# A change to a kernel

A Trainium2 kernel in raw Bass. Each change is traced through the code before it is run; then its result is given, and at the end why.

## The inputs

From the reference program:

~~~python
D_MODEL = 2048
BATCH = 1
SEQ = 256
DEPTH = 1
EPS = 1e-6
NEG_INF = -1e30
FORCE = 1e9
ROPE_THETA = 500000.0
Q_BLOCK = 128
MLA_HEADS = 16
MLA_NOPE = 128
MLA_ROPE = 64
MLA_QK = MLA_NOPE + MLA_ROPE
MLA_V = 128
MLA_Q_RANK = 512
MLA_KV_RANK = 512
NSA_HEADS = 16
NSA_GROUPS = 4
NSA_HPG = NSA_HEADS // NSA_GROUPS
NSA_DK = 192
NSA_DV = 128
NSA_ROPE = NSA_DK // 4
CMP_LEN = 32
CMP_STRIDE = 16
CMP_HIDDEN_K = 4 * NSA_DK
CMP_HIDDEN_V = 4 * NSA_DV
SLC_LEN = 64
SLC_TOPK = 16
WINDOW = 512
SLC_Q_CHUNK = 32
N_BRANCHES = 2
D_FF = -(-8 * D_MODEL // (3 * 256)) * 256
IN_SIZES = (
    MLA_Q_RANK, MLA_KV_RANK, MLA_ROPE,
    NSA_HEADS * NSA_DK,
    NSA_GROUPS * NSA_DK, NSA_GROUPS * NSA_DV,
    NSA_GROUPS * NSA_DK, NSA_GROUPS * NSA_DV,
    NSA_GROUPS * NSA_DK, NSA_GROUPS * NSA_DV,
    NSA_HEADS * 3,
    N_BRANCHES * D_MODEL,
)
D_IN = sum(IN_SIZES)
kernel_name = "hybrid_mla_nsa_gated_swiglu"
~~~

The reference program's inputs, by name, type and shape:

~~~text
x: float32 [1, 256, 2048]
attn_norm_g: float32 [1, 2048]
w_in: float32 [1, 2048, 12144]
mla_q_lat_g: float32 [1, 512]
mla_kv_lat_g: float32 [1, 512]
mla_w_uq: float32 [1, 512, 3072]
mla_w_uk: float32 [1, 512, 2048]
mla_w_uv: float32 [1, 512, 2048]
mla_q_norm_g: float32 [1, 192]
mla_k_norm_g: float32 [1, 192]
nsa_q_norm_g: float32 [1, 192]
nsa_k_norm_g: float32 [1, 3, 192]
cmp_pe_k: float32 [1, 32, 192]
cmp_pe_v: float32 [1, 32, 128]
cmp_k_w1: float32 [1, 6144, 768]
cmp_k_b1: float32 [1, 768]
cmp_k_w2: float32 [1, 768, 192]
cmp_k_b2: float32 [1, 192]
cmp_v_w1: float32 [1, 4096, 512]
cmp_v_b1: float32 [1, 512]
cmp_v_w2: float32 [1, 512, 128]
cmp_v_b2: float32 [1, 128]
w_proj_mla: float32 [1, 2048, 2048]
w_proj_nsa: float32 [1, 2048, 2048]
w_out: float32 [1, 2048, 2048]
ffn_norm_g: float32 [1, 2048]
w_ffn_gate: float32 [1, 2048, 5632]
w_ffn_up: float32 [1, 2048, 5632]
w_ffn_down: float32 [1, 5632, 2048]
~~~

## The kernel

This version passes the check below. Parts that the changes do not touch are left out, as marked.

~~~python
from contextlib import ExitStack, nullcontext
import concourse.bass as bass
from concourse import mybir
F32 = mybir.dt.float32
F32R = mybir.dt.float32r
BF16 = mybir.dt.bfloat16
ALU = mybir.AluOpType
ACT = mybir.ActivationFunctionType
AXX = mybir.AxisListType.X
P = 128
D = 2048
SEQ = 256
TT = SEQ // P
KD = D // P
EPS = 1e-6
HEADS, GROUPS = 16, 4
HPG = HEADS // GROUPS
DK, DV = 192, 128
RANK = 512
MLA_NOPE, MLA_ROT, NSA_ROT = 128, 64, 48
CMP_LEN, CMP_STRIDE = 32, 16
NCMP = (SEQ - CMP_LEN) // CMP_STRIDE + 1
CROWS = GROUPS * NCMP
HID_K, HID_V = 4 * DK, 4 * DV
HALF = DK // 2
D_FF = -(-8 * D // (3 * 256)) * 256
KF = D_FF // P
N = 512
NT = D // N
FT = D_FF // N
# ... lines 31 to 34 left out
O_Q = O_KR + MLA_ROT
O_KC = O_Q + HEADS * DK
# ... lines 37 to 47 left out
NCONST, NFIRST = 22, 5
class Step:
    def __init__(self, kind, kinds=(), bank=None, which=None, tile=None, pair=None, slot=None, job=None, lo=None, hi=None,
                 weight=None, col=None, lhs=None, chunk=None, m=None, width=None, rows=None, step=0, start=0,
                 first=False, last=False, off=None, w=None, c0=None, c1=None, h=None):
        self.kind, self.kinds, self.bank, self.which, self.tile, self.pair = kind, kinds, bank, which, tile, pair
        self.slot, self.job, self.lo, self.hi, self.h = slot, job, lo, hi, h
        self.weight, self.col, self.lhs, self.chunk, self.m, self.width, self.rows = weight, col, lhs, chunk, m, width, rows
        self.step, self.start, self.first, self.last = step, start, first, last
        self.off, self.w, self.c0, self.c1 = off, w, c0, c1
        self.base, self.per, self.ahead = {}, {}, None
class Phase:
    def __init__(self, steps, times=1):
        self.steps, self.times = steps, times
# ... lines 62 to 80 left out
def count(s, i, kind, more=0):
    n, per = s.base.get(kind, 0) + more, s.per.get(kind, 0)
    return i * per + n if per else n
def wait(eng, sem, value):
    if isinstance(value, int) and value <= 0:
        return
    eng.wait_ge(sem, value)
def tile_units(out, weight, col, lhs, chunks, width, per_unit, rows=P, k0=0, **about):
    steps = []
    for c in range(0, chunks, per_unit):
        m = min(per_unit, chunks - c)
        steps.append(Step("unit", ("unit",), bank=out, weight=weight, col=col, lhs=lhs, chunk=k0 + c, m=m,
                          width=width, rows=rows, first=c == 0, last=c + m == chunks, **about))
    return steps
def weave(units, extras):
    steps = []
    for k, u in enumerate(units):
        steps.append(u)
        steps += extras.get(k, [])
    for k in sorted(extras):
        if k >= len(units):
            steps += extras[k]
    return steps
def done(bank, what, **about):
    return Step("done_" + what, ("tile" + bank,), bank=bank, **about)
# ... lines 106 to 111 left out
def turn_heads(which, a, b, before=0):
# ... lines 113 to 128 left out
    return extras
def merge_extras(*many):
    out = {}
    for e in many:
        for k, v in e.items():
# ... lines 134 to 171 stand in the diff
    u += tile_units("B", "mla_w_uv", 0, "ckv", 4, N, 2, step=N)
    u += tile_units("A", "w_in", O_GM, "x", KD, N, 2, step=N)
    ex = {1: [done("A", "mla_k"), k_sq("mla")],
          2: [k_scale("mla")],
          3: [done("B", "mla_q", h=0), q_sq("mla", 0)],
# ... lines 177 to 181 left out
    u = tile_units("A", "ks_kw", 0, "x", KD, 2 * DK, 2, step=DK)
    u += tile_units("B", "vs_vw", 0, "x", KD, 2 * DV, 4, step=DV)
    u += tile_units("A", "w_in", O_Q, "x", KD, 2 * DK, 2, step=4 * DK)
    u += tile_units("B", "w_in", O_Q + 2 * DK, "x", KD, 2 * DK, 2, step=4 * DK)
    u += tile_units("A", "w_proj_mla", 0, "om", KD, N, 2, step=N)
    ex = {7: [done("A", "nsa_k"), k_sq("nsa")],
# ... lines 188 to 196 left out
    def merged(back):
        u = tile_units("A", "w_in", O_GM + D, "x", KD, N, 2, step=N, start=0 if not back else N)
        u += tile_units("B", "w_proj_nsa", 0, "on", KD, N, 2, step=N, start=0 if not back else N)
        ex = {7: [done("A", "gate_n")], 15: [Step("done_y_n", ("tileB", "merged"), bank="B", tile=back)]}
# ... lines 201 to 207 left out
    for n in range(NT):
        bank = "AB"[n % 2]
        what, t = ("turn_h", n - 1) if n else ("turn_merged", NT - 1)
        ex = {k + 1: [Step(what, ("fill", "sfill"), pair=k, tile=t)] for k in range(2)}
        g += weave(tile_units(bank, "w_out", n * N, "m", KD, N, 2), ex) + [done(bank, "h", tile=n)]
    phases.append(Phase(g))
    def ffn(back):
        u = tile_units("A", "w_ffn_gate", 0, "x", KD, N, 2, step=N, start=N if back else 0)
        u += tile_units("B", "w_ffn_up", 0, "x", KD, N, 2, step=N, start=N if back else 0)
        ex = {7: [Step("done_ff_gate", ("tileA", "ff"), bank="A")], 15: [done("B", "ff_up")]}
# ... lines 218 to 228 left out
        bank = "AB"[n % 2]
        u = tile_units(bank, "w_ffn_down", n * N, "ff", KF, N, 2)
        ex = {2: [Step("turn_ff", ("fill", "sfill"), pair=0, tile=FT - 1)], 3: [Step("turn_ff", ("fill", "sfill"), pair=1, tile=FT - 1)]} if n == 0 else {}
# ... lines 232 to 234 left out
def build(nc, A, out):
    PH = schedule()
    with ExitStack() as ctx:
        def sem(name):
            return ctx.enter_context(nc.semaphore(name))
# ... lines 240 to 247 left out
        def sb(name, shape, dt=F32):
# ... lines 249 to 257 left out
        rot = sb("rot", [P, 4, 128])
        ident = sb("ident", [P, P])
        identb = sb("identb", [P, P], BF16)
        maskb = sb("maskb", [P, P], BF16)
        cmaskb = sb("cmaskb", [P, TT, GROUPS, CROWS], BF16)
        cos_n = sb("cos_n", [P, TT, NSA_ROT // 2])
        sin_n = sb("sin_n", [P, TT, NSA_ROT // 2])
        cos_c = sb("cos_c", [CROWS, NSA_ROT // 2])
        sin_c = sb("sin_c", [CROWS, NSA_ROT // 2])
        g_head = sb("g_head", [P, 6, DK])
# ... lines 268 to 281 left out
        x_sb = over("x_sb", [P, TT, D], F32, 16)
        rows_sb = over("rows_sb", [2 * KD, P], F32, 32)
        pe_k_sb = over("pe_k_sb", [CMP_LEN, DK], F32, 32.5)
        pe_v_sb = over("pe_v_sb", [CMP_LEN, DV], F32, 33.25)
        fk = [over(f"fk_{p}", [HALF, 2 * CMP_LEN, CROWS], F32R, 16 + 15 * k) for k, p in enumerate(("hi", "lo"))]
        fv = [over(f"fv_{p}", [P, CMP_LEN, CROWS], F32R, 46 + 7.5 * k) for k, p in enumerate(("hi", "lo"))]
        lat = over("lat", [P, TT, 2, RANK], F32, 61)
        kv = over("kv", [P, TT, 1280], F32, 69)
        kc_turned = over("kc_turned", [HALF, GROUPS, 2, SEQ], F32, 79)
        vc_turned = over("vc_turned", [P, GROUPS, SEQ], F32, 87)
        flat = over("flat", [P, CMP_LEN, CROWS], F32, 91)
        g_lat = over("g_lat", [P, 2, RANK], F32, 98.5)
        cos_m = over("cos_m", [P, TT, MLA_ROT // 2], F32, 102.5)
        sin_m = over("sin_m", [P, TT, MLA_ROT // 2], F32, 102.75)
        peT_k = over("peT_k", [HALF, 2, CMP_LEN], F32, 103)
        peT_v = over("peT_v", [P, CMP_LEN], F32, 103.25)
        hid = over("hid", [CROWS, HID_K + HID_V], F32, 69)
        hid_a = over("hid_a", [CROWS, HID_K + HID_V], F32, 74)
        b1 = over("b1", [CROWS, HID_K + HID_V], F32, 79)
        hT = [over(f"hT_{p}", [P, 10, CROWS], F32R, 84 + 2.5 * k) for k, p in enumerate(("hi", "lo"))]
        kc = over("kc", [CROWS, DK], F32, 89)
# ... lines 303 to 320 left out
        S, TP, OP, QT = ps[4], ps[5], ps[6], ps[7]
        rx, hrx, msx = small[:, 0:2], small[:, 2:4], small[:, 4:6]
        ms, rs = small[:, 8:24], small[:, 24:40]
        mhalf = small[:, 40:56]
        mx, nm, sm, rc = small[:, 56:59], small[:, 59:62], small[:, 62:65], small[:, 65:68]
        hss, rh, rh2 = small[:, 72:80], small[:, 80:82], small[:, 82:84]
# ... lines 327 to 332 left out
        const = sem("const")
        const0 = sem("const0")
        bias_in = sem("bias_in")
        x_in = [sem(f"x_in{q}") for q in range(NT)]
        xt_in = sem("xt_in")
        ready = sem("ready")
        loaded = [sem(f"loaded{k}") for k in range(RING)]
        hi_made, split, used = sem("hi_made"), sem("split"), sem("used")
# ... lines 341 to 347 stand in the diff
        turned, pt_out, valued, o_hi, o_free = sem("turned"), sem("pt_out"), sem("valued"), sem("o_hi"), sem("o_free")
        act_tmp, dve_tmp = {}, {}
        acted = {k: sem("acted_" + k) for k in ("hidden_k", "hidden_v", "gate_m", "gate_n", "ff", "krg")}
        made = {k: sem("made_" + k) for k in ("hidden_k", "hidden_v", "cmp_k", "cmp_v", "merged", "h", "ff", "gates", "arg_k", "arg_v")}
        cmp_normed = sem("cmp_normed")
        h_rstd = sem("h_rstd")
        h_ms, h_pow, cmp_rstd = sem("h_ms"), sem("h_pow"), sem("cmp_rstd")
        out_ready, stored = sem("out_ready"), sem("stored")
# ... lines 356 to 365 left out
        def pieces(u, i, k):
            r0, r1 = u.chunk * u.rows, (u.chunk + u.m) * u.rows
            step = u.step
            dst = raw[0:u.rows, k, 0:u.m * u.width].rearrange("p (c n) -> p c n", c=u.m)
            def src(name, col, width):
# ... lines 371 to 390 left out
        def halves(u):
            b = BANK[u.bank]
            if u.lhs == "fk":
                return [(0, 0, 512, b[0]), (0, 512, HID_K, b[1])]
# ... lines 395 to 407 stand in the diff
                    sp.dma_start(dst, src).then_inc(loaded[k], 16)
        for n, ph in enumerate(PH):
            us = [s for s in ph.steps if s.kind == "unit"]
            nxt = []
# ... lines 412 to 431 left out
        def split_hi(act, s, i, more, rows, n):
            k = slot_of(s, more)
            act.wait_ge(loaded[k], load_count(s, i, more))
            wait(act, used, count(s, i, "unit", more + 1 - RING))
            nc.scalar.activation(whi[0:rows, k, 0:n], raw[0:rows, k, 0:n], ACT.Copy).then_inc(hi_made, 1)
        def split_lo(dve, s, i, more, rows, n):
            k = slot_of(s, more)
            wait(dve, hi_made, count(s, i, "unit", more + 1))
            nc.vector.tensor_tensor(wlo[0:rows, k, 0:n], raw[0:rows, k, 0:n], whi[0:rows, k, 0:n].bitcast(F32),
                                    ALU.subtract).then_inc(split, 1)
        FB = [QT, TP, S, OP]
        PAIRED = ("turn_merged", "turn_h", "turn_ff")
        def bank_of_queries(s):
# ... lines 445 to 450 stand in the diff
            b = [(0, P, 0), (P, 3 * P, 1)]
            return b + [(3 * P, 3 * P + CROWS, s.job % 2)] if s.which == "nsa" else b
        def order(s):
            if s.which == "mla":
                return (0, 1)
# ... lines 456 to 480 stand in the diff
                wait(act, filled, count(s, i, "fill", 1))
                for c in range(src.shape[1]):
                    kw = {"scale": gain[:, c:c + 1]} if gain is not None else {}
                    ins = copy(hi[:, c, :], src[:, c, :], **kw)
                ins.then_inc(fill_hi, 1)
            first = True
            for s, i in walk(act, PH):
                k = s.kind
                if k == "unit":
                    if first:
                        for m in range(AHEAD):
                            split_hi(act, s, i, m, P, SLOT)
                        first = False
                    if s.ahead:
                        split_hi(act, s, i, AHEAD, *s.ahead)
                elif k == "turn_x":
                    f = FB[s.bank][:, :].rearrange("p (c n) -> p c n", c=2)
                    act.wait_ge(fill_out, 1)
# ... lines 499 to 510 stand in the diff
                                                   ACT.Tanh, scale=hrx[:, t:t + 1])
                    ins.then_inc(free[s.bank], 1)
                elif k == "done_lat":
                    act.wait_ge(used, count(s, i, "unit"))
                    for t in range(TT):
                        ins = copy(lat[:, t, s.which, :], BANK[s.bank][t][:, :], scale=rx[:, t:t + 1])
                    ins.then_inc(free[s.bank], 1)
                elif k == "turn_kc":
                    wait(act, filled, count(s, i, "fill", 1))
                    copy(kc_turned[:, s.slot, :, :].rearrange("p c n -> p (c n)"), QT[0:HALF, :]).then_inc(fill_out, 1)
# ... lines 521 to 541 stand in the diff
                    copy(hT[0][:, s.c0:s.c1, :], QT[:, 0:n * CROWS].rearrange("p (c n) -> p c n", c=n)).then_inc(fill_hi, 1)
                elif k == "turn_cmp":
                    wait(act, filled, count(s, i, "fill", 1))
                    copy(kcT[:], QT[0:HALF, 0:2 * CROWS].rearrange("p (c n) -> p c n", c=2)).then_inc(fill_out, 1)
                elif k == "done_mla_k":
                    act.wait_ge(used, count(s, i, "unit"))
                    for t in range(TT):
                        ins = copy(qk_m[:, t, 4:8, 0:MLA_NOPE], BANK[s.bank][t][:, :].rearrange("p (h n) -> p h n", h=HPG))
                    ins.then_inc(free[s.bank], 1)
                elif k == "done_mla_q":
                    act.wait_ge(used, count(s, i, "unit"))
                    for t in range(TT):
                        ins = copy(qk_m[:, t, s.h:s.h + 2, :], BANK[s.bank][t][:, 0:2 * DK].rearrange("p (h n) -> p h n", h=2))
                    ins.then_inc(free[s.bank], 1)
                elif k == "done_mla_v":
                    act.wait_ge(used, count(s, i, "unit"))
# ... lines 558 to 560 left out
                elif k in ("done_nsa_k", "done_nsa_q"):
                    act.wait_ge(used, count(s, i, "unit"))
                    h0 = 4 if k == "done_nsa_k" else s.h
                    for t in range(TT):
                        ins = copy(qk_n[:, t, h0:h0 + 2, :], BANK[s.bank][t][:, 0:2 * DK].rearrange("p (h n) -> p h n", h=2),
                                   scale=rx[:, t:t + 1])
                    ins.then_inc(free[s.bank], 1)
                elif k == "done_nsa_v":
                    act.wait_ge(used, count(s, i, "unit"))
                    for t in range(TT):
                        ins = copy(v_n[:, t, :, :], BANK[s.bank][t][:, 0:2 * DV].rearrange("p (h n) -> p h n", h=2),
                                   scale=rx[:, t:t + 1])
# ... lines 573 to 608 left out
                elif k == "turn_merged":
                    hi = mT[0]
# ... lines 611 to 633 left out
                elif k == "done_down":
                    act.wait_ge(free[s.bank], count(s, i, "tile" + s.bank, 1))
                    cols = slice(s.tile * N, (s.tile + 1) * N)
                    act.dma_start(out.rearrange("(t p) n -> p t n", p=P)[:, :, cols], h[:, :, cols]).then_inc(stored, 16)
            act.wait_ge(stored, 16 * NT)
        @block.vector
        def _(dve):
            def fence():
                nc.vector.drain()
            def turn_split(s, i, src, hi, lo, gain=None):
                wait(dve, fill_hi, count(s, i, "sfill", 1))
# ... lines 645 to 650 left out
                ins.then_inc(fill_out, 1)
            def square_sum(x, acc, j):
                wide = not isinstance(j, int)
                nc.vector.tensor_tensor_reduce(j if wide else junk[0:x.shape[0], j, 0:x.shape[1]], x, x, 1.0, 0.0, ALU.mult, ALU.add, acc)
                if wide:
# ... lines 656 to 668 stand in the diff
                if k == "unit":
                    if first:
                        for m in range(AHEAD):
                            split_lo(dve, s, i, m, P, SLOT)
                        first = False
                    if s.ahead:
                        split_lo(dve, s, i, AHEAD, *s.ahead)
                elif k == "setup":
                    dve.wait_ge(filled, 1)
                    nc.vector.tensor_copy(gcols[:], QT[:, 0:2 * KD])
                    nc.vector.tensor_copy(peT_k[:], QT[0:HALF, 32:96].rearrange("p (c n) -> p c n", c=2))
                    nc.vector.tensor_copy(peT_v[:], QT[:, 96:128]).then_inc(fill_out, 1)
                elif k == "turn_x":
# ... lines 682 to 691 stand in the diff
                    fence()
                    gv = gsig.rearrange("p (t h b) -> p t h b", t=TT, b=3)
                    for j in range(2):
# ... lines 695 to 703 stand in the diff
                    else:
                        c = int(s.which[1])
                        src, pe = kc_turned[:, :, c, :], peT_k[:, c, :]
                    for half in range(2):
                        a = src[:, :, half * CMP_STRIDE:half * CMP_STRIDE + NCMP * CMP_STRIDE].rearrange("p g (b l) -> p l g b", l=CMP_STRIDE)
                        l0 = half * CMP_STRIDE
                        ins = nc.vector.tensor_tensor(flat[0:n, l0:l0 + CMP_STRIDE, :].rearrange("p l (g b) -> p l g b", g=GROUPS), a,
# ... lines 711 to 722 stand in the diff
                    for t in range(TT):
                        square_sum(lat[:, t, s.which, :], ms[:, t:t + 1], rot[:].rearrange("p a n -> p (a n)"))
# ... lines 725 to 732 stand in the diff
                    ins.then_inc(scaled, 1)
                elif k == "turn_lat":
# ... lines 735 to 743 stand in the diff
                        w = min(512, n - o)
                        ins = nc.vector.tensor_tensor(hid[:, c0 + o:c0 + o + w], BANK[s.bank][b][0:CROWS, 0:w], b1[:, c0 + o:c0 + o + w], ALU.add)
                    ins.then_inc(free[s.bank], 1)
                    fence()
                    nc.vector.tensor_tensor(a, x, x, ALU.mult)
# ... lines 749 to 759 stand in the diff
                    wait(dve, fill_hi, count(s, i, "sfill", 1))
                    nc.vector.tensor_tensor(hT[1][:, s.c0:s.c1, :], QT[:, 0:n * CROWS].rearrange("p (c n) -> p c n", c=n),
                                            hT[0][:, s.c0:s.c1, :].bitcast(F32), ALU.subtract).then_inc(fill_out, 1)
                elif k == "done_cmp_k":
# ... lines 764 to 778 stand in the diff
                    x1, x2 = kc[:, 0:hw], kc[:, hw:2 * hw]
                    t = [rot[0:CROWS, 2, 32 * q:32 * q + hw] for q in range(4)]
                    for q, (xx, cs) in enumerate(((x1, cos_c), (x2, sin_c), (x2, cos_c), (x1, sin_c))):
                        nc.vector.tensor_tensor(t[q], xx, cs[:], ALU.mult)
                    fence()
                    nc.vector.tensor_tensor(x1, t[0], t[1], ALU.subtract)
                    nc.vector.tensor_tensor(x2, t[2], t[3], ALU.add).then_inc(cmp_normed, 1)
                    fence()
                elif k == "gains":
                    dve.wait_ge(const, 16 * (NCONST - NFIRST))
# ... lines 789 to 792 left out
                    def rotation(table, cos, sin, g, start, hw):
                        for n, (cs, g0) in enumerate(((cos, start), (sin, start + hw), (cos, start + hw), (sin, start))):
                            nc.vector.tensor_tensor(table[:, n, :, :], cs[:], g_head[:, g, g0:g0 + hw].unsqueeze(1).to_broadcast([P, TT, hw]), ALU.mult)
                    with_query(1, 0, slice(MLA_NOPE, DK), slice(0, MLA_NOPE))
                    for kg in (3, 4, 5):
                        with_query(kg, 2, slice(0, NSA_ROT), slice(NSA_ROT, DK))
# ... lines 799 to 804 stand in the diff
                    fence()
                    nc.vector.tensor_tensor(kr[:], kr[:], g_head[:, 1, MLA_NOPE:DK].unsqueeze(1).to_broadcast([P, TT, MLA_ROT]), ALU.mult)
                    fence()
                    x1, x2 = kr[:, :, 0:hw], kr[:, :, hw:2 * hw]
                    q4 = [junk[:, q, 0:TT * hw].rearrange("p (t n) -> p t n", t=TT) for q in range(4)]
# ... lines 810 to 815 left out
                elif k == "k_sq":
                    X = head_view(s.which)[0]
                    dve.wait_ge(free["A"], count(s, i, "tileA"))
# ... lines 819 to 829 left out
                elif k == "k_scale":
                    X = head_view(s.which)[0]
# ... lines 832 to 840 left out
                elif k == "q_sq":
                    X = head_view(s.which)[0]
# ... lines 843 to 936 left out
                        ins = nc.vector.scalar_tensor_tensor(out=ft[:, t, :], in0=ft[:, t, :], scalar=1.0, in1=BANK["A"][t][:, :],
                                                             op0=ALU.add, op1=ALU.mult)
# ... lines 939 to 943 left out
                        ins = nc.vector.scalar_tensor_tensor(out=ft[:, t, :], in0=ft[:, t, :], scalar=hs2[:, t:t + 1], in1=BANK["B"][t][:, :],
                                                             op0=ALU.mult, op1=ALU.mult)
# ... lines 946 to 956 left out
        def _(pool):
            def fence():
                nc.gpsimd.drain()
            def rsqrt(dst, src, n, rows=P):
                return nc.gpsimd.tensor_tensor(dst, src, mhalf[0:rows, 0:n], ALU.pow)
            def rotate(X, h0, start, hw, tables, before):
# ... lines 963 to 971 left out
                nc.gpsimd.tensor_tensor(x2, t[2], t[3], ALU.add).then_inc(roped, 1)
# ... lines 973 to 975 left out
            pool.wait_ge(ms_x, 1)
            rsqrt(rx, msx, TT).then_inc(x_rstd, 1)
            pool.wait_ge(const, 16 * (NCONST - NFIRST))
            for s, i in walk(pool, PH):
                k = s.kind
                if k == "lat_a":
                    pool.wait_ge(ms_ready, count(s, i, "ms", 1))
# ... lines 983 to 989 stand in the diff
                elif k == "k_sq":
                    n = TT * (HPG if s.which == "mla" else 2)
                    pool.wait_ge(ms_ready, count(s, i, "ms", 1))
                    rsqrt(rs[:, 0:n], ms[:, 0:n], n).then_inc(rstd_ready, 1)
# ... lines 994 to 1000 left out
                elif k == "k_scale" and s.which == "nsa":
                    pool.wait_ge(scaled, count(s, i, "scale", 1))
                    rotate(qk_n, 4, 0, NSA_ROT // 2, (cos_n[:], sin_n[:], cos_n[:], sin_n[:]), None)
                elif k == "q_sq":
                    X, _, tables, start, hw = head_view(s.which)
                    b = bank_of_queries(s)
                    pool.wait_ge(free[b], count(s, i, "tile" + b))
# ... lines 1008 to 1016 left out
        def _(pe):
# ... lines 1018 to 1024 left out
            for s, i in walk(pe, PH):
                k = s.kind
                if k in PAIRED:
                    pe.wait_ge(fill_out, count(s, i, "fill", -1))
                elif "fill" in s.kinds and k not in ("setup", "turn_x"):
                    pe.wait_ge(fill_out, count(s, i, "fill"))
# ... lines 1031 to 1044 stand in the diff
                    pe.wait_ge(split, count(s, i, "unit", 1))
                    sl = slot_of(s)
                    outs = halves(s)
                    M_ = CROWS if s.lhs in ("fk", "fv", "hk", "hv") else P
                    for c in range(s.m):
                        first, last = s.first and c == 0, s.last and c == s.m - 1
                        for t, c0, c1, bank in outs:
                            dst = bank[0:M_, 0:c1 - c0]
# ... lines 1053 to 1057 left out
                    ins.then_inc(used, 1)
                elif k == "setup":
                    pe.wait_ge(const0, 16 * NFIRST)
# ... lines 1061 to 1091 left out
                elif k == "turn_heads":
                    X = head_view(s.which)[0]
# ... lines 1094 to 1154 left out
                    pe.wait_ge(free["B"], count(s, i, "tileB"))
# ... lines 1156 to 1177 left out
    c["cos_c"], c["sin_c"] = tables(np.tile(end, GROUPS), NSA_ROT)
# ... lines 1179 to 1197 left out
~~~

## The check

Each version is built for the chip and then run in the instruction-level simulator with its race detector on. The run must end, and the outputs must be finite and agree with the reference within bounds. A version can fail by a data race, a semaphore race, a deadlock, NaN or inf, wrong values, a read of memory that it has not written, or a refusal by the build. The simulator fills memory that was never written with NaN and refuses most reads of bytes that still belong to an earlier tile. The race detector takes semaphore waits and drains, with what follows from them, as order. Queue order serves between TensorE's matmuls and transposes, except in the row-tile case below; on another engine it does not order a compute instruction's write after an earlier compute instruction's read, whatever the distance. It also counts as data races, when nothing orders them, two engines on one PSUM bank and 32-partition quadrant, reads included; two matmuls from different row tiles of one tiling mode into one bank and quadrant; and two Pool instructions in which different Q7 cores both read or both write the same 16 partitions, the cores being counted from each operand's start partition. A wait on an engine's compute instruction covers its earlier compute instructions. Most reads of SBUF or PSUM bytes last written under another tensor's name are refused, padding included.

## Change 1, to the kernel above

~~~diff
--- before.py
+++ after.py
@@ -134,38 +134,49 @@
             out.setdefault(k, []).extend(v)
     return out
 def schedule():
-    phases = [Phase([Step("setup", ("fill",))] +
-                    [Step("turn_x", ("fill", "sfill"), pair=c, bank=c % 4) for c in range(KD // 2)])]
-    b = tile_units("A", "w_in", O_KC, "x", KD, N, 2) + [done("A", "kv", off=0, w=N)]
-    b += tile_units("B", "w_in", O_KC + N, "x", KD, N, 2) + [done("B", "kv", off=N, w=N)]
+    def turn_x(c):
+        return Step("turn_x", ("fill", "sfill"), pair=c, bank=c % 4)
+    first = tile_units("A", "w_in", O_KC, "x", KD, N, 2)
+    for c, u in enumerate(first):
+        u.pair = c
+    ex = {c: [turn_x(c + 2)] for c in range(KD // 2 - 2)}
+    for q in range(NT):
+        ex[q + NT] = ex.get(q + NT, []) + [Step("x_squares", tile=q)]
+    b = [Step("setup", ("fill",)), turn_x(0), turn_x(1)] + weave(first, ex)
+    b += weave(tile_units("B", "w_in", O_KC + N, "x", KD, N, 2),
+               {0: [Step("x_ms")], 2: [done("A", "kv", off=0, w=N)], 3: [Step("gains")]}) + [done("B", "kv", off=N, w=N)]
     b += tile_units("A", "w_in", O_KC + 2 * N, "x", KD, 256, 4) + [done("A", "kv", off=2 * N, w=256)]
-    krg = tile_units("B", "kr_gates", 0, "x", KD, MLA_ROT + 3 * HEADS, 8)
-    b += krg + [done("B", "krg")]
-    cq = tile_units("A", "w_in", 0, "x", KD, N, 2)
-    b += weave(cq, {0: [Step("turn_kc", ("fill",), slot=0)], 1: [Step("turn_kc", ("fill",), slot=1)],
-                    2: [Step("turn_kc", ("fill",), slot=2), Step("turn_vc", ("fill",), slot=0)],
-                    3: [Step("turn_vc", ("fill",), slot=1), Step("flat", ("flat",), which="v")], 4: [Step("turn_kc", ("fill",), slot=3)],
-                    5: [Step("flat", ("flat",), which="k0")], 6: [Step("flat", ("flat",), which="k1")]})
+    b += tile_units("B", "kr_gates", 0, "x", KD, MLA_ROT + 3 * HEADS, 8) + [done("B", "krg")]
+    def flat(which):
+        return [[Step("flat_make", ("flat_make",), which=which)], [Step("flat_hi", ("flat_hi",), which=which)],
+                [Step("flat_lo", ("flat_lo",), which=which)]]
+    def turned(kind, slot):
+        return [Step("turn_" + kind, ("fill",), slot=slot)]
+    k0, k1, v = flat("k0"), flat("k1"), flat("v")
+    b += weave(tile_units("A", "w_in", 0, "x", KD, N, 2),
+               {0: turned("kc", 0), 1: turned("kc", 1), 2: turned("kc", 2), 3: turned("kc", 3) + k0[0], 4: k0[1],
+                5: k0[2] + k1[0], 6: k1[1] + turned("vc", 0), 7: k1[2] + turned("vc", 1)})
     b += [done("A", "lat", which=0)]
-    phases.append(Phase(b))
+    def lat_turn(which, pair):
+        return [Step("turn_lat", ("fill", "sfill"), which=which, pair=pair)]
+    fk = tile_units("B", "cmp_k_w1", 0, "fk", CMP_LEN * 2, HID_K, 1, rows=HALF)
+    ckv = tile_units("A", "w_in", RANK, "x", KD, N, 2)
+    ex = {4: [Step("lat_a", ("ms",), which=0)], 7: [Step("lat_b", ("scale",), which=0)], 10: lat_turn(0, 0), 12: lat_turn(0, 1),
+          14: v[0], 17: v[1], 20: v[2], 24: [Step("load_b")], 26: [Step("shared_key")]}
+    for n in range(5):
+        ex.setdefault(12 + 10 * n, []).append(ckv[n])
+    b += weave(fk, ex)
     fv = tile_units("B", "cmp_v_w1", 0, "fv", CMP_LEN, HID_V, 2)
-    c = weave(fv, {1: [Step("gains")], 2: [Step("lat_a", ("ms",), which=0)], 5: [Step("lat_b", ("scale",), which=0)],
-                   8: [Step("turn_lat", ("fill", "sfill"), which=0, pair=0)], 10: [Step("turn_lat", ("fill", "sfill"), which=0, pair=1)],
-                   12: [Step("load_b")]})
-    fk = tile_units("A", "cmp_k_w1", 0, "fk", CMP_LEN * 2, HID_K, 1, rows=HALF)
-    c += weave(fk, {0: [done("B", "hidden_v")],
-                    20: [Step("turn_hidden", ("fill", "sfill"), c0=6, c1=10)]})
-    ckv = tile_units("B", "w_in", RANK, "x", KD, N, 2)
+    w2k = tile_units("A", "cmp_k_w2", 0, "hk", HID_K // P, DK, 3)
     w2v = tile_units("A", "cmp_v_w2", 0, "hv", HID_V // P, DV, 4)
-    w2k = tile_units("A", "cmp_k_w2", 0, "hk", HID_K // P, DK, 3)
-    c += weave(ckv, {0: [done("A", "hidden_k")], 1: w2v + [done("A", "cmp_v")],
-                     4: [Step("turn_hidden", ("fill", "sfill"), c0=0, c1=4)], 5: [Step("turn_hidden", ("fill", "sfill"), c0=4, c1=6)],
-                     6: w2k + [done("A", "cmp_k")],
-                     7: [done("B", "lat", which=1), Step("cmp_norm", ("cmp_norm",)), Step("lat_a", ("ms",), which=1),
-                         Step("lat_b", ("scale",), which=1),
-                         Step("turn_lat", ("fill", "sfill"), which=1, pair=0), Step("turn_lat", ("fill", "sfill"), which=1, pair=1),
-                         Step("turn_cmp", ("fill",))]})
-    phases.append(Phase(c))
+    b += [done("B", "hidden_k"), ckv[5], Step("tanh", which="k")]
+    b += weave(fv, {0: [ckv[6]], 1: [Step("gelu", which="k")], 2: [ckv[7], done("A", "lat", which=1)],
+                    3: [Step("turn_hidden", ("fill", "sfill"), c0=0, c1=4)], 4: [Step("turn_hidden", ("fill", "sfill"), c0=4, c1=6)],
+                    5: [Step("lat_a", ("ms",), which=1)], 6: w2k + [done("A", "cmp_k")], 7: [Step("lat_b", ("scale",), which=1)],
+                    8: [Step("cmp_norm", ("cmp_norm",))], 9: lat_turn(1, 0), 10: lat_turn(1, 1), 12: [Step("turn_cmp", ("fill",))]})
+    b += [done("B", "hidden_v"), Step("tanh", which="v"), Step("gelu", which="v"), Step("turn_hidden", ("fill", "sfill"), c0=6, c1=10)]
+    b += w2v + [done("A", "cmp_v")]
+    phases = [Phase(b)]
     u = tile_units("A", "mla_w_uk", 0, "ckv", 4, N, 2, step=N)
     u += tile_units("B", "mla_w_uq", 0, "cq", 4, 2 * DK, 2, step=4 * DK)
     u += tile_units("A", "mla_w_uq", 2 * DK, "cq", 4, 2 * DK, 2, step=4 * DK)
@@ -341,7 +352,7 @@
         free = {"A": sem("freeA"), "B": sem("freeB")}
         filled, fill_hi, fill_out = sem("filled"), sem("fill_hi"), sem("fill_out")
         ms_ready, rstd_ready, scaled, roped = sem("ms_ready"), sem("rstd_ready"), sem("scaled"), sem("roped")
-        x_rstd = sem("x_rstd")
+        x_rstd, half_rstd = sem("x_rstd"), sem("half_rstd")
         ms_x = sem("ms_x")
         flat_made, flat_hi, flat_out = sem("flat_made"), sem("flat_hi"), sem("flat_out")
         scored, negmax, exped, probs = sem("scored"), sem("negmax"), sem("exped"), sem("probs_ready")
@@ -395,13 +406,34 @@
             if u.lhs in ("fv", "hk", "hv"):
                 return [(0, 0, u.width, b[0])]
             return [(t, 0, u.width, b[t]) for t in range(TT)]
+        consts = (
+            (rows_sb[0:KD, :], A["attn_norm_g"].rearrange("(c p) -> c p", p=P)),
+            (rows_sb[KD:2 * KD, :], A["ffn_norm_g"].rearrange("(c p) -> c p", p=P)),
+            (pe_k_sb[:], A["cmp_pe_k"]), (pe_v_sb[:], A["cmp_pe_v"]), (ident[:], A["ident"]),
+            (identb[:], A["identb"]), (maskb[:], A["maskb"]),
+            (cmaskb[:], A["cmaskb"].rearrange("(t p) g c -> p t g c", p=P)),
+            (cos_m[:], A["cos_m"].rearrange("(t p) c -> p t c", p=P)), (sin_m[:], A["sin_m"].rearrange("(t p) c -> p t c", p=P)),
+            (cos_n[:], A["cos_n"].rearrange("(t p) c -> p t c", p=P)), (sin_n[:], A["sin_n"].rearrange("(t p) c -> p t c", p=P)),
+            (cos_c[:], A["cos_c"]), (sin_c[:], A["sin_c"]),
+            (g_head[:, 0, :], A["mla_q_norm_g"].partition_broadcast(P)), (g_head[:, 1, :], A["mla_k_norm_g"].partition_broadcast(P)),
+            (g_head[:, 2, :], A["nsa_q_norm_g"].partition_broadcast(P)),
+            (g_head[:, 3, :], A["nsa_k_norm_g"][0].partition_broadcast(P)),
+            (g_head[:, 4, :], A["nsa_k_norm_g"][1].partition_broadcast(P)),
+            (g_head[:, 5, :], A["nsa_k_norm_g"][2].partition_broadcast(P)),
+            (g_lat[:, 0, :], A["mla_q_lat_g"].partition_broadcast(P)), (g_lat[:, 1, :], A["mla_kv_lat_g"].partition_broadcast(P)),
+        )
+        assert len(consts) == NCONST
         @block.sync
         def _(sp):
-            for q in range(NT):
-                sp.dma_start(x_sb[:, :, q * N:(q + 1) * N], A["x"].rearrange("(t p) n -> p t n", p=P)[:, :, q * N:(q + 1) * N]).then_inc(x_in[q], 16)
             for u, i in walk(sp, PH):
                 if u.kind != "unit":
                     continue
+                q = u.pair
+                if q is not None and q < NT:
+                    sp.dma_start(x_sb[:, :, q * N:(q + 1) * N], A["x"].rearrange("(t p) n -> p t n", p=P)[:, :, q * N:(q + 1) * N]).then_inc(x_in[q], 16)
+                elif q == NT:
+                    for dst, src in consts[NFIRST:]:
+                        sp.dma_start(dst, src).then_inc(const, 16)
                 k = slot_of(u)
                 wait(sp, split, count(u, i, "unit", 1 - RING))
                 for dst, src in pieces(u, i, k):
@@ -445,6 +477,12 @@
             return "AB"[(s.h == 0) == (s.which == "mla")]
         def head_view(which):
             return (qk_m, qkT_m, rot_m, MLA_NOPE, MLA_ROT // 2) if which == "mla" else (qk_n, qkT_n, rot_n, 0, NSA_ROT // 2)
+        def flat_part(s, part):
+            if s.which == "v":
+                return fv[part][:]
+            return fk[part][:, int(s.which[1])::2, :]
+        def hidden_cols(which):
+            return slice(0, HID_K) if which == "k" else slice(HID_K, HID_K + HID_V)
         def query(s):
             return s.job if s.which == "mla" else s.job // 2
         def branches(s):
@@ -456,25 +494,8 @@
             return (1, 2, 0) if s.job % 2 else (0, 1, 2)
         @block.scalar
         def _(act):
-            consts = (
-                (rows_sb[0:KD, :], A["attn_norm_g"].rearrange("(c p) -> c p", p=P)),
-                (rows_sb[KD:2 * KD, :], A["ffn_norm_g"].rearrange("(c p) -> c p", p=P)),
-                (pe_k_sb[:], A["cmp_pe_k"]), (pe_v_sb[:], A["cmp_pe_v"]), (ident[:], A["ident"]),
-                (identb[:], A["identb"]), (maskb[:], A["maskb"]),
-                (cmaskb[:], A["cmaskb"].rearrange("(t p) g c -> p t g c", p=P)),
-                (cos_m[:], A["cos_m"].rearrange("(t p) c -> p t c", p=P)), (sin_m[:], A["sin_m"].rearrange("(t p) c -> p t c", p=P)),
-                (cos_n[:], A["cos_n"].rearrange("(t p) c -> p t c", p=P)), (sin_n[:], A["sin_n"].rearrange("(t p) c -> p t c", p=P)),
-                (cos_c[:], A["cos_c"]), (sin_c[:], A["sin_c"]),
-                (g_head[:, 0, :], A["mla_q_norm_g"].partition_broadcast(P)), (g_head[:, 1, :], A["mla_k_norm_g"].partition_broadcast(P)),
-                (g_head[:, 2, :], A["nsa_q_norm_g"].partition_broadcast(P)),
-                (g_head[:, 3, :], A["nsa_k_norm_g"][0].partition_broadcast(P)),
-                (g_head[:, 4, :], A["nsa_k_norm_g"][1].partition_broadcast(P)),
-                (g_head[:, 5, :], A["nsa_k_norm_g"][2].partition_broadcast(P)),
-                (g_lat[:, 0, :], A["mla_q_lat_g"].partition_broadcast(P)), (g_lat[:, 1, :], A["mla_kv_lat_g"].partition_broadcast(P)),
-            )
-            assert len(consts) == NCONST
-            for n, (dst, src) in enumerate(consts):
-                act.dma_start(dst, src).then_inc(const0 if n < NFIRST else const, 16)
+            for dst, src in consts[:NFIRST]:
+                act.dma_start(dst, src).then_inc(const0, 16)
             def copy(dst, src, **kw):
                 return nc.scalar.activation(dst, src, ACT.Copy, **kw)
             def turn_split(s, i, src, hi, gain=None):
@@ -499,12 +520,13 @@
                     turn_split(s, i, f, xT_hi[:, 2 * s.pair:2 * s.pair + 2, :], gcols[:, 2 * s.pair:2 * s.pair + 2])
                 elif k == "done_kv":
                     act.wait_ge(x_rstd, 1)
-                    act.wait_ge(used, count(s, i, "unit"))
+                    act.wait_ge(used, KD // 2 if s.off == 0 else count(s, i, "unit"))
                     for t in range(TT):
                         ins = copy(kv[:, t, s.off:s.off + s.w], BANK[s.bank][t][:, 0:s.w], scale=rx[:, t:t + 1])
                     ins.then_inc(free[s.bank], 1)
                 elif k == "done_krg":
                     act.wait_ge(used, count(s, i, "unit"))
+                    act.wait_ge(half_rstd, 1)
                     for t in range(TT):
                         copy(kr[:, t, :], BANK[s.bank][t][:, 0:MLA_ROT], scale=rx[:, t:t + 1])
                         ins = nc.scalar.activation(gsig[:, t * 48:t * 48 + 48], BANK[s.bank][t][:, MLA_ROT:MLA_ROT + 48],
@@ -521,21 +543,15 @@
                 elif k == "turn_vc":
                     wait(act, filled, count(s, i, "fill", 1))
                     copy(vc_turned[:, 2 * s.slot:2 * s.slot + 2, :].rearrange("p c n -> p (c n)"), QT[:, :]).then_inc(fill_out, 1)
-                elif k == "flat":
-                    act.wait_ge(flat_made, count(s, i, "flat", 1))
-                    if s.which == "v":
-                        copy(fv[0][:], flat[:]).then_inc(flat_hi, 1)
-                    else:
-                        c = int(s.which[1])
-                        copy(fk[0][:, c::2, :], flat[0:HALF]).then_inc(flat_hi, 1)
+                elif k == "flat_hi":
+                    act.wait_ge(flat_made, count(s, i, "flat_make"))
+                    copy(flat_part(s, 0), flat[0:P if s.which == "v" else HALF]).then_inc(flat_hi, 1)
                 elif k == "turn_lat":
                     turn_split(s, i, QT[:, :].rearrange("p (c n) -> p c n", c=2), latT[s.which][0][:, 2 * s.pair:2 * s.pair + 2, :])
-                elif k in ("done_hidden_k", "done_hidden_v"):
-                    kk = k[-1]
-                    cols = slice(0, HID_K) if kk == "k" else slice(HID_K, HID_K + HID_V)
-                    act.wait_ge(made["arg_" + kk], 1)
-                    nc.scalar.activation(hid_a[:, cols], hid_a[:, cols], ACT.Tanh,
-                                         scale=0.7978845608028654).then_inc(acted["hidden_" + kk], 1)
+                elif k == "tanh":
+                    act.wait_ge(made["arg_" + s.which], 1)
+                    a = hid_a[:, hidden_cols(s.which)]
+                    nc.scalar.activation(a, a, ACT.Tanh, scale=0.7978845608028654).then_inc(acted["hidden_" + s.which], 1)
                 elif k == "turn_hidden":
                     wait(act, filled, count(s, i, "fill", 1))
                     n = s.c1 - s.c0
@@ -656,13 +672,6 @@
                     fence()
             nc.vector.memset(junk[:, 0, 0:8], 0.0).then_inc(o_free, 1)
             fence()
-            for q in range(NT):
-                dve.wait_ge(x_in[q], 16)
-                for t in range(TT):
-                    square_sum(x_sb[:, t, q * N:(q + 1) * N], hss[:, t * NT + q:t * NT + q + 1], rot[:].rearrange("p a n -> p (a n)"))
-            nc.vector.tensor_reduce(msx, hss.rearrange("p (t n) -> p t n", t=TT), AXX, ALU.add)
-            fence()
-            nc.vector.tensor_scalar(msx, msx, 1.0 / D, EPS, ALU.mult, ALU.add).then_inc(ms_x, 1)
             first = True
             for s, i in walk(dve, PH):
                 k = s.kind
@@ -682,10 +691,18 @@
                     f = FB[s.bank][:, :].rearrange("p (c n) -> p c n", c=2)
                     c0 = 2 * s.pair
                     turn_split(s, i, f, xT_hi[:, c0:c0 + 2, :], xT_lo[:, c0:c0 + 2, :], gcols[:, c0:c0 + 2])
-                    if s.pair == KD // 2 - 1:
-                        dve.wait_ge(x_rstd, 1)
-                        nc.vector.tensor_scalar(hrx, rx, 0.5, None, ALU.mult)
-                        fence()
+                elif k == "x_squares":
+                    dve.wait_ge(x_in[s.tile], 16)
+                    q = s.tile
+                    for t in range(TT):
+                        square_sum(x_sb[:, t, q * N:(q + 1) * N], hss[:, t * NT + q:t * NT + q + 1], rot[:].rearrange("p a n -> p (a n)"))
+                elif k == "x_ms":
+                    nc.vector.tensor_reduce(msx, hss.rearrange("p (t n) -> p t n", t=TT), AXX, ALU.add)
+                    fence()
+                    nc.vector.tensor_scalar(msx, msx, 1.0 / D, EPS, ALU.mult, ALU.add).then_inc(ms_x, 1)
+                elif k == "done_kv" and s.off == 0:
+                    dve.wait_ge(x_rstd, 1)
+                    nc.vector.tensor_scalar(hrx, rx, 0.5, None, ALU.mult).then_inc(half_rstd, 1)
                 elif k == "done_krg":
                     dve.wait_ge(free[s.bank], count(s, i, "tile" + s.bank, 1))
                     nc.vector.tensor_scalar(gsig, gsig, 0.5, 0.5, ALU.mult, ALU.add)
@@ -695,9 +712,9 @@
                         for t in range(TT):
                             nc.vector.tensor_copy(gates[:, :, j, t:t + 1], gv[:, t, :, 1 + j:2 + j])
                         nc.vector.tensor_copy(gates[:, :, j, 2:3], gv[:, j, :, 0:1])
-                elif k == "flat":
+                elif k == "flat_make":
                     dve.wait_ge(fill_out, count(s, i, "fill"))
-                    wait(dve, flat_out, count(s, i, "flat"))
+                    wait(dve, flat_out, count(s, i, "flat_lo"))
                     n = P if s.which == "v" else HALF
                     if s.which == "v":
                         src, pe = vc_turned, peT_v[:, :]
@@ -711,12 +728,10 @@
                                                       pe[:, l0:l0 + CMP_STRIDE].unsqueeze(2).unsqueeze(3).to_broadcast([n, CMP_STRIDE, GROUPS, NCMP]),
                                                       ALU.add)
                     ins.then_inc(flat_made, 1)
-                    dve.wait_ge(flat_hi, count(s, i, "flat", 1))
-                    if s.which == "v":
-                        hi, lo = fv[0][:], fv[1][:]
-                    else:
-                        hi, lo = fk[0][:, c::2, :], fk[1][:, c::2, :]
-                    nc.vector.tensor_tensor(lo, flat[0:n], hi.bitcast(F32), ALU.subtract).then_inc(flat_out, 1)
+                elif k == "flat_lo":
+                    dve.wait_ge(flat_hi, count(s, i, "flat_hi"))
+                    nc.vector.tensor_tensor(flat_part(s, 1), flat[0:P if s.which == "v" else HALF], flat_part(s, 0).bitcast(F32),
+                                            ALU.subtract).then_inc(flat_out, 1)
                 elif k == "lat_a":
                     b = "AB"[s.which]
                     dve.wait_ge(free[b], count(s, i, "tile" + b))
@@ -725,8 +740,6 @@
                     nc.vector.tensor_scalar(ms[:, 0:2], ms[:, 0:2], 1.0 / RANK, EPS, ALU.mult, ALU.add).then_inc(ms_ready, 1)
                 elif k == "lat_b":
                     dve.wait_ge(rstd_ready, count(s, i, "ms"))
-                    if s.which == 0:
-                        dve.wait_ge(const, 16 * (NCONST - NFIRST))
                     for t in range(TT):
                         ins = nc.vector.scalar_tensor_tensor(out=lat[:, t, s.which, :], in0=lat[:, t, s.which, :], scalar=rs[:, t:t + 1],
                                                              in1=g_lat[:, s.which, :], op0=ALU.mult, op1=ALU.mult)
@@ -735,9 +748,9 @@
                     p2 = slice(2 * s.pair, 2 * s.pair + 2)
                     turn_split(s, i, QT[:, :].rearrange("p (c n) -> p c n", c=2), latT[s.which][0][:, p2, :], latT[s.which][1][:, p2, :])
                 elif k in ("done_hidden_k", "done_hidden_v"):
-                    kk = k[-1]
-                    c0, n = (0, HID_K) if kk == "k" else (HID_K, HID_V)
-                    x, a = hid[:, c0:c0 + n], hid_a[:, c0:c0 + n]
+                    cols = hidden_cols(k[-1])
+                    c0, n = cols.start, cols.stop - cols.start
+                    x, a = hid[:, cols], hid_a[:, cols]
                     dve.wait_ge(used, count(s, i, "unit"))
                     dve.wait_ge(bias_in, 64)
                     for b, o in enumerate(range(0, n, 512)):
@@ -749,11 +762,13 @@
                     fence()
                     nc.vector.tensor_scalar(a, a, 0.044715, 1.0, ALU.mult, ALU.add)
                     fence()
-                    nc.vector.tensor_tensor(a, a, x, ALU.mult).then_inc(made["arg_" + kk], 1)
-                    dve.wait_ge(acted["hidden_" + kk], 1)
+                    nc.vector.tensor_tensor(a, a, x, ALU.mult).then_inc(made["arg_" + k[-1]], 1)
+                elif k == "gelu":
+                    x, a = hid[:, hidden_cols(s.which)], hid_a[:, hidden_cols(s.which)]
+                    dve.wait_ge(acted["hidden_" + s.which], 1)
                     nc.vector.tensor_scalar(a, a, 0.5, 0.5, ALU.mult, ALU.add)
                     fence()
-                    nc.vector.tensor_tensor(x, a, x, ALU.mult).then_inc(made["hidden_" + kk], 1)
+                    nc.vector.tensor_tensor(x, a, x, ALU.mult).then_inc(made["hidden_" + s.which], 1)
                     fence()
                 elif k == "turn_hidden":
                     n = s.c1 - s.c0
@@ -764,15 +779,15 @@
                     dve.wait_ge(used, count(s, i, "unit"))
                     nc.vector.tensor_tensor(kc[:], BANK[s.bank][0][0:CROWS, 0:DK], b2[:, 0:DK], ALU.add).then_inc(free[s.bank], 1)
                     fence()
-                    square_sum(kc[:], ms[0:CROWS, 0:1], 0)
-                    fence()
-                    nc.vector.tensor_scalar(ms[0:CROWS, 0:1], ms[0:CROWS, 0:1], 1.0 / DK, EPS, ALU.mult, ALU.add).then_inc(made["cmp_k"], 1)
+                    square_sum(kc[:], ms[0:CROWS, 8:9], 0)
+                    fence()
+                    nc.vector.tensor_scalar(ms[0:CROWS, 8:9], ms[0:CROWS, 8:9], 1.0 / DK, EPS, ALU.mult, ALU.add).then_inc(made["cmp_k"], 1)
                 elif k == "done_cmp_v":
                     dve.wait_ge(used, count(s, i, "unit"))
                     nc.vector.tensor_tensor(v_c[:], BANK[s.bank][0][0:CROWS, 0:DV], b2[:, DK:], ALU.add).then_inc(free[s.bank], 1)
                 elif k == "cmp_norm":
                     dve.wait_ge(cmp_rstd, 1)
-                    nc.vector.scalar_tensor_tensor(out=kc[:], in0=kc[:], scalar=rs[0:CROWS, 0:1], in1=g_head[0:CROWS, 3, :],
+                    nc.vector.scalar_tensor_tensor(out=kc[:], in0=kc[:], scalar=rs[0:CROWS, 8:9], in1=g_head[0:CROWS, 3, :],
                                                    op0=ALU.mult, op1=ALU.mult)
                     fence()
                     hw = NSA_ROT // 2
@@ -799,6 +814,8 @@
                     rotation(rot_m, cos_m, sin_m, 0, MLA_NOPE, MLA_ROT // 2)
                     rotation(rot_n, cos_n, sin_n, 2, 0, NSA_ROT // 2)
                     fence()
+                elif k == "shared_key":
+                    dve.wait_ge(free["B"], count(s, i, "tileB"))
                     hw = MLA_ROT // 2
                     for t in range(TT):
                         square_sum(kr[:, t, :], ms_kr[:, t:t + 1], t)
@@ -983,7 +1000,7 @@
                     rsqrt(rs[:, 0:TT], ms[:, 0:TT], TT).then_inc(rstd_ready, 1)
                 elif k == "done_cmp_k":
                     pool.wait_ge(made["cmp_k"], 1)
-                    rsqrt(rs[0:CROWS, 0:1], ms[0:CROWS, 0:1], 1, CROWS).then_inc(cmp_rstd, 1)
+                    rsqrt(rs[0:CROWS, 8:9], ms[0:CROWS, 8:9], 1, CROWS).then_inc(cmp_rstd, 1)
                 elif k == "h_norm":
                     pool.wait_ge(h_ms, 1)
                     rsqrt(rh, msh, TT).then_inc(h_pow, 1)
@@ -1031,14 +1048,18 @@
                 if k == "unit":
                     if s.first:
                         wait(pe, free[s.bank], count(s, i, "tile" + s.bank))
-                        if s.lhs != "x" or s.weight == "w_ffn_gate":
+                        if s.pair is not None:
+                            pe.wait_ge(fill_out, 2 + s.pair)
+                        elif s.lhs != "x" or s.weight == "w_ffn_gate":
                             wait(pe, fill_out, count(s, i, "fill"))
                             if s.lhs in ("fk", "fv"):
-                                pe.wait_ge(flat_out, 1 if s.lhs == "fv" else 3)
+                                pe.wait_ge(flat_out, 3 if s.lhs == "fv" else 2)
                             if s.lhs in ("om", "on"):
                                 pe.wait_ge(o_free, count(s, i, "head", 1))
                         else:
                             wait(pe, fill_out, 1 + KD // 2)
+                    elif s.pair is not None:
+                        pe.wait_ge(fill_out, 2 + s.pair)
                     elif s.lhs in ("ff", "m") or s.weight == "w_ffn_gate":
                         if s.chunk >= (KF if s.lhs == "ff" else KD) - 4:
                             wait(pe, fill_out, count(s, i, "fill"))
~~~

### Trace

1. The hunks, in order.
 - `schedule()`: three phases become one. `turn_x` is woven into the first tile. New steps are `x_squares`, `x_ms`, `flat_make`/`flat_hi`/`flat_lo`, `tanh`, `gelu` and `shared_key`. fk moves to bank B before fv, ckv moves to bank A, and k0 and k1 come before v.
 - Semaphores: `half_rstd` is added.
 - `consts` leaves the scalar block. Sync now issues `x_in[q]` beside units 0 to 3 and the 17 later constants at unit 4.
 - Helpers `flat_part` and `hidden_cols` are added.
 - Scalar: `done_kv` waits `used` 8 for off 0, `done_krg` waits `half_rstd`, and the flat and tanh code is split.
 - Vector: squares become steps, `hrx` moves to `done_kv`, flat and gelu are split, `lat_b` loses its const wait, and the compressed-key statistic moves to column 8 of `ms`/`rs`. `shared_key` is cut out of `gains`.
 - Pool: `rsqrt` uses column 8.
 - PE: units with a `pair` wait `fill_out` 2 + pair; fk waits `flat_out` 2 and fv waits 3.

2. Unit totals. Old: 8+8+4+2+8+16+64+8+1+2 = 121. New: 8+8+4+2+8, fk 64, ckv 8 (five in fk, then ckv[5], [6], [7]), fv 16, w2k 2, w2v 1 = 121. Ring parity into the later phases is unchanged.

3. Does the start deadlock? The order is setup, tx0, tx1, u0, tx2, u1, ..., u5, tx7 and squares 1, u6, u7. Unit c covers chunks 2c and 2c+1, which are turn_x(c). `pe.wait_ge(fill_out, 2 + s.pair)` is setup plus c+1 turns: 2 at u0, 5 at u3, 9 at u7. Each of those turns stands before its unit on every engine. Sync issues `x_in[3]` at unit 3, whose only blocking wait is `split`, count 4 - RING. Turns 6 and 7 and square 3 come after unit 3. Closed. PE's own `turn_x` waits are left out, but the order of fills is the same as before.

4. Statistics of x. Squares sit at indices 4 to 7 and `x_ms` after the first B unit. The wide `square_sum` ends in a fence, so `tensor_reduce(msx, hss...)` reads drained data. Then `ms_x` goes 1, Pool writes `rx`, `x_rstd` goes 1, Scalar runs `done_kv` and Vector writes `hrx`. `done_kv` sits after B unit 2 and waits `used` 8, the whole A tile; later units write bank B only. The next A tile waits `free["A"]` 1. `hrx` is read by Scalar behind `half_rstd`. Closed.

5. Constants. Pool waits `const` after `x_rstd`; Sync issues those DMAs at unit 4, which depends on neither. Vector's `gains` waits all 272 before `lat_b`, `shared_key` and `cmp_norm`, so the wait removed from `lat_b` is covered in program order.

6. x_sb (16 to 32 KiB) is overlaid by fk_hi (16 to 31) and fk_lo (31 to 46). Can flat_hi overwrite x_sb while squares read it? Scalar waits `flat_made`, which Vector increments after the squares, and a wait covers that engine's earlier instructions. Vector's own flat_lo write comes after the fences of the squares. PE's reads for the turns lie behind `filled`. Closed.

7. The flats.
 - turn_kc(3) and make k0 are at index 3, hi at 4, lo at 5, then make k1. `flat_make` waits `fill_out` for all fills before it, so the four kc slots are there, and `flat_out` 1 before it rewrites `flat`.
 - `flat_hi` waits `flat_made` = number of makes so far (1, 2, 3); `flat_lo` waits `flat_hi` likewise. Scalar's read of `flat` is covered through lo.
 - v runs at fk indices 14, 17 and 20, after both turn_vc.
 - fk needs `flat_out` 2 (k0, k1) and fv needs 3. The renamed constants match the new order.

8. Banks and accumulation. fk fills B while ckv[0..4] go to A at indices 12, 22, 32, 42, 52. Their groups lie in different banks, so by the Trainium skill's PSUM page one group's `first_mm` cannot clear the other's bits. ckv[0] waits `free["A"]` 3: kv, kv, lat 0. fv waits `free["B"]` 3: kv, krg, hidden_k. w2k waits A 4, after lat 1; w2v waits A 5, after cmp_k. All were released earlier.

9. `lat_a` still has `b = "AB"[s.which]`, yet latent 1 is now in A. Does Vector read `lat[:, t, 1, :]` before Scalar's `done_lat` wrote it? At fv index 5 the wait is `free["B"]` >= 3, which says nothing of the A tile. The question stays open on that line alone.

10. Continuing step 9: `done_lat` stands after fv[2]. After it Scalar runs turn_hidden at indices 3 and 4, each ending in `fill_hi`. Vector's turn_hidden does `wait(dve, fill_hi, count(s, i, "sfill", 1))` for those same increments before index 5. The check lets a wait on an engine's compute instruction cover its earlier compute instructions, so the copies into `lat` are ordered before the squares. The stale letter is harmless here. Latent 0 waits A with count 3 and is exact.

11. Column 8. `ms` and `rs` are 16 wide, so 8:9 is in range. `lat_a`(1) at index 5 writes `ms[:,0:2]`, cmp_k at 6 uses column 8, and `lat_b` at 7 reads `rs[:,0:2]`. Without the move, Pool's cmp_k `rsqrt` would have overwritten a live `rs` column; with it the two are disjoint. Pool meets lat_a and then done_cmp_k in that order, matching Vector. All Pool operands printed here start at partition 0.

12. Hidden layers. `done_hidden_k` waits `used` for all fk; `arg_k` goes to Scalar's `tanh` after ckv[5]; `gelu` at fv 1 waits `acted`; turn_hidden is at 3. Scalar blocked in tanh has already made ckv[5]'s hi part, so Vector and PE are not starved. hid and hid_a (69 to 79) lie on kv, whose turns come before fk on PE and so are covered by `used`. hT (84 to 89) and kc (89 on) lie on turned keys and values last read by flat_make v, which fv and everything behind it follow. For v the chain done, tanh, gelu, turn is sequential.

13. b1 (79 to 84) lies on kc_turned. `load_b` is at index 24, after v's lo at 20; its waits are left out. If Scalar issues it, that engine has already waited `flat_made` 3. The addresses of latT and kcT, now written while fv is live, are also left out.

14. `shared_key` waits `free["B"]` 2, so krg is copied out. `gains` ends in a fence, so `g_head` and the tables are drained. `cmp_norm` uses `rot` after `lat_a`'s fenced squares.

15. The printed lines show no fault. The riskiest access is Vector's read of latent 1 behind a wait on the wrong bank; the `fill_hi` wait in turn_hidden closes it. What remains is the unseen body of load_b and unseen overlay addresses. The forecast is a pass.

Verdict before the run: it passes the check (chance of passing: 77 in 100).

### Result

The version passed the check.

## Why change 1 passed

A near version failed with a data race:

~~~text
RaceCondition: Single-core race (core 0)
WRITE(small_74) without proper synchronization with prior op READ(small_74) which is Pool instruction #9, but this WRITE is only synchronized with Pool instructions through #8.
Prior Instruction I-5709 :  PL TensorTensor wait:S[ms_ready]>=2 out=[dt.float32@small_74_set+24:[[208, 128], [1, 2]]] in=[dt.float32@small_74_set+8:[[208, 128], [1, 2]], dt.float32@small_74_set+40:[[208, 128], [1, 2]]] op=AluOpType.pow  update:S[rstd_ready]++1
[cut]
~~~

From that version to this one:

~~~diff
--- before.py
+++ after.py
@@ -780,7 +780,7 @@
                     nc.vector.tensor_tensor(kc[:], BANK[s.bank][0][0:CROWS, 0:DK], b2[:, 0:DK], ALU.add).then_inc(free[s.bank], 1)
                     fence()
-                    square_sum(kc[:], ms[0:CROWS, 0:1], 0)
-                    fence()
-                    nc.vector.tensor_scalar(ms[0:CROWS, 0:1], ms[0:CROWS, 0:1], 1.0 / DK, EPS, ALU.mult, ALU.add).then_inc(made["cmp_k"], 1)
+                    square_sum(kc[:], ms[0:CROWS, 8:9], 0)
+                    fence()
+                    nc.vector.tensor_scalar(ms[0:CROWS, 8:9], ms[0:CROWS, 8:9], 1.0 / DK, EPS, ALU.mult, ALU.add).then_inc(made["cmp_k"], 1)
                 elif k == "done_cmp_v":
                     dve.wait_ge(used, count(s, i, "unit"))
@@ -788,5 +788,5 @@
                 elif k == "cmp_norm":
                     dve.wait_ge(cmp_rstd, 1)
-                    nc.vector.scalar_tensor_tensor(out=kc[:], in0=kc[:], scalar=rs[0:CROWS, 0:1], in1=g_head[0:CROWS, 3, :],
+                    nc.vector.scalar_tensor_tensor(out=kc[:], in0=kc[:], scalar=rs[0:CROWS, 8:9], in1=g_head[0:CROWS, 3, :],
                                                    op0=ALU.mult, op1=ALU.mult)
                     fence()
@@ -1001,5 +1001,5 @@
                 elif k == "done_cmp_k":
                     pool.wait_ge(made["cmp_k"], 1)
-                    rsqrt(rs[0:CROWS, 0:1], ms[0:CROWS, 0:1], 1, CROWS).then_inc(cmp_rstd, 1)
+                    rsqrt(rs[0:CROWS, 8:9], ms[0:CROWS, 8:9], 1, CROWS).then_inc(cmp_rstd, 1)
                 elif k == "h_norm":
                     pool.wait_ge(h_ms, 1)
~~~

The change puts compressed-key work between the two halves of the second latent's norm: `lat_a` at fv index 5, `done_cmp_k` at 6, `lat_b` at 7. Vector waits for Pool's `rsqrt(rs[:, 0:TT], ms[:, 0:TT], TT)` only in `lat_b`, by `dve.wait_ge(rstd_ready, count(s, i, "ms"))`. So `done_cmp_k` may write statistics while Pool still reads `ms[:, 0:2]`.

`square_sum(kc[:], ms[0:CROWS, 8:9], 0)` keeps it right: `ms` starts at `small` column 8, so Pool reads columns 8 and 9 and this write goes to column 16. On the `rs` side it is 24 and 25 against 32.

The near version wrote `ms[0:CROWS, 0:1]`. Its message names Pool I-5709, with `wait:S[ms_ready]>=2`, reading `small` from +8, and an unordered WRITE; the writer is cut off, but is likely that `square_sum`. The rule, from the message and the check: a write needs a wait covering the other engine's earlier read. `rs` column 0 would be exposed likewise (not run as a separate fault).

The kernel before the change used column 0 safely: `done("A", "cmp_k")` and `cmp_norm`, with its `cmp_rstd` wait, preceded the second `lat_a`.

On a chip. No chip run of this version is shown, and a pass in the simulator leaves that open.

The trace in hindsight. The forecast was right. Step 11 decided it: columns 0:2 and 8:9 are disjoint in both `ms` and `rs`. It named only the `rs` overwrite as the danger avoided; the near run stopped on the `ms` read. Steps 9 and 10 hold: the `fill_hi` wait in `turn_hidden` covers `done_lat` despite `b = "AB"[s.which]`. Recounted: 121 units, 272 on `const`, `flat_out` 2 and 3, tile counts 3, 4 and 5.

Step 13 rested on left-out lines (the waits of `load_b`, the addresses of `latT` and `kcT`), and step 3 in part on PE's unprinted `turn_x` waits. The pass settles these for the simulator only.

To carry over. When a reordering puts new work between a statistic's hand-off to another engine and the wait for its result, check that the new work's scratch columns, read and written, are disjoint from the columns still in flight.
